# A change to a kernel

A Trainium2 kernel in raw Bass for eight cores. Each change is traced through the code before it is run; then its result is given, and at the end why.

## The inputs

From the reference program:

~~~python
D_MODEL = 1024
BATCH = 8
SEQ = 4096
DEPTH = 2
D_MIX = D_MODEL
D_FOURIER = D_MIX // 2
F_GROUPS = 4
F_GROUP_DIM = D_FOURIER // F_GROUPS
D_GLA_V = D_MIX - D_FOURIER
GLA_HEADS = 4
DV_HEAD = D_GLA_V // GLA_HEADS
DK_HEAD = DV_HEAD // 2
D_GLA_K = GLA_HEADS * DK_HEAD
GATE_RANK = 16
GATE_LOGIT_NORMALIZER = 16.0
CHUNK = 64
D_FF = -(-8 * D_MODEL // (3 * 256)) * 256
EPS = 1e-6
IN_SIZES = (D_FOURIER, D_GLA_K, D_GLA_K, D_GLA_V, D_GLA_V, GATE_RANK, GATE_RANK)
IN_COLS = sum(IN_SIZES)
IN_OFFSETS = tuple(int(o) for o in np.cumsum(IN_SIZES)[:-1])
def setup_inputs(seed: int = 0) -> dict:
    key = jax.random.key(seed)
    ks = jax.random.split(key, 16)
    nrm = lambda k, shape, scale: jax.random.normal(k, shape, jnp.float32) * scale
    gain = lambda k: 1.0 + 0.02 * jax.random.normal(k, (DEPTH, D_MODEL), jnp.float32)
    return {
        "x": jax.random.normal(ks[0], (BATCH, SEQ, D_MODEL), jnp.float32),
        "norm_mix_pre": gain(ks[1]),
        "w_in": nrm(ks[2], (DEPTH, D_MODEL, IN_COLS), D_MODEL ** -0.5),
        "w_alpha_fwd": nrm(ks[3], (DEPTH, GATE_RANK, D_GLA_K), GATE_RANK ** -0.5),
        "b_alpha_fwd": nrm(ks[4], (DEPTH, D_GLA_K), 0.1),
        "w_alpha_bwd": nrm(ks[5], (DEPTH, GATE_RANK, D_GLA_K), GATE_RANK ** -0.5),
        "b_alpha_bwd": nrm(ks[6], (DEPTH, D_GLA_K), 0.1),
        "gla_out_norm": 1.0 + 0.02 * jax.random.normal(ks[7], (DEPTH, DV_HEAD), jnp.float32),
        "w_out": nrm(ks[8], (DEPTH, D_MIX, D_MODEL), D_MIX ** -0.5),
        "norm_mix_post": gain(ks[9]),
        "norm_ffn_pre": gain(ks[10]),
        "w_ffn_gate": nrm(ks[11], (DEPTH, D_MODEL, D_FF), D_MODEL ** -0.5),
        "w_ffn_up": nrm(ks[12], (DEPTH, D_MODEL, D_FF), D_MODEL ** -0.5),
        "w_ffn_down": nrm(ks[13], (DEPTH, D_FF, D_MODEL), D_FF ** -0.5),
        "norm_ffn_post": gain(ks[14]),
    }
~~~

## The kernel

This version passes the check below. Parts that the changes do not touch are left out, as marked.

~~~python
import numpy as np
import ml_dtypes
import concourse.bass as bass
import concourse.mybir as mybir
from concourse.bass_utils import run_bass_kernel_spmd
F32 = mybir.dt.float32
BF16 = mybir.dt.bfloat16
AF = mybir.ActivationFunctionType
ALU = mybir.AluOpType
S = 4096
D = 1024
NT = S // 128
DFF = 2816
NF = DFF // 128
INC = 2080
EPS = 1e-6
DEPTH = 2
ARENA_COLS = 52736
FOLD = [(hf, j) for hf in range(2) for j in range(4)]
# ... lines 20 to 26 stand in the diff
        "square": (6, 9, 12, 15), "norm": (7, 10, 13, 16), "gate": (8, 11, 14, 17), "back": (9, 12, 15, 18)}
TURN, TAIL = 12, 33
DFT_AT = (0, 1, 3, 4, 6, 7, 9, 10, 12, 14, 15, 17, 18, 20, 21, 23, 24)
FOLD_AT = (26, 26, 27, 27, 28, 28, 30, 30)
FOLD_BANK = (0, 1, 2, 4, 5, 6, 0, 1)
SLOT = (0, 2, 1, 3)
class Sig:
    def __init__(self, nc, name, plan, step=1):
        self.name, self.step, self.n = name, step, 0
        self.sem = nc.alloc_semaphore(name)
        self.table = {}
        self.plan = plan.get(name)
    def __call__(self, *key):
        self.n += self.step
        self.table[key] = self.n
        return self.sem, self.step
    def at(self, *key):
        return self.step if self.plan is None else self.plan[key]
class Waits:
    def __init__(self, e):
        self.e, self.met = e, {}
    def wait_ge(self, sig, *key):
        v = sig.at(*key)
        if self.met.get(sig.name, 0) < v:
            self.met[sig.name] = v
            self.e.wait_ge(sig.sem, v)
def emit(nc, plan):
    sigs = {}
    def sig(name, step=1):
        sigs[name] = Sig(nc, name, plan, step)
        return sigs[name]
# ... lines 58 to 62 left out
    norm_mix_pre = dt_in("norm_mix_pre", [DEPTH, D])
    w_in = dt_in("w_in", [DEPTH, D, INC])
    w_af = dt_in("w_alpha_fwd", [DEPTH, 16, 256])
    b_af = dt_in("b_alpha_fwd", [DEPTH, 256])
    w_ab = dt_in("w_alpha_bwd", [DEPTH, 16, 256])
    b_ab = dt_in("b_alpha_bwd", [DEPTH, 256])
    gla_on = dt_in("gla_out_norm", [DEPTH, 128])
    w_out = dt_in("w_out", [DEPTH, D, D])
    norm_mix_post = dt_in("norm_mix_post", [DEPTH, D])
    norm_ffn_pre = dt_in("norm_ffn_pre", [DEPTH, D])
    w_gate = dt_in("w_ffn_gate", [DEPTH, D, DFF])
    w_up = dt_in("w_ffn_up", [DEPTH, D, DFF])
    w_down = dt_in("w_ffn_down", [DEPTH, DFF, D])
    norm_ffn_post = dt_in("norm_ffn_post", [DEPTH, D])
    c_ident = dt_in("c_ident", [128, 128], BF16)
    c_mz = dt_in("c_mz", [128, 4, 512], BF16)
    c_fw = dt_in("c_fw", [128, 4, 512], BF16)
    c_sgn = dt_in("c_sgn", [128, 1])
    c_alt = dt_in("c_alt", [128, 2], BF16)
    c_amul = dt_in("c_amul", [128, 4])
    c_dft0 = dt_in("c_dft0", [2, 1024, 512], BF16)
    c_dft1 = dt_in("c_dft1", [2, 1024, 1024], BF16)
    c_dft2 = dt_in("c_dft2", [2, 512, 512], BF16)
    c_tri = dt_in("c_tri", [2, 128, 128], BF16)
    y_out = nc.dram_tensor("y", [S, D], F32, kind="ExternalOutput").ap()
    def scratch(name, shape, dt):
        return nc.dram_tensor(name, shape, dt, kind="Internal").ap()
    xb_d = scratch("xb_d", [S, D], F32)
    q_d, k_d = (scratch(n, [8, 128, 1024], BF16) for n in ("q_d", "k_d"))
# ... lines 92 to 98 stand in the diff
    class Space:
        def __init__(self, lo, hi):
            self.p, self.hi = lo, hi
        def f32(self, cols, parts=128):
            a = self.p
            self.p += cols
            assert self.p <= self.hi, (self.p, self.hi)
            return arena[0:parts, a:a + cols]
        def bf16(self, cols, parts=128):
            a = self.p
            self.p += (cols + 1) // 2
            assert self.p <= self.hi, (self.p, self.hi)
            return arena[0:parts, a:self.p].bitcast(BF16)
        def ring(self, n, cols, dt=F32, parts=128):
            return [self.f32(cols, parts) if dt == F32 else self.bf16(cols, parts) for _ in range(n)]
    R1 = 1600
    sp = Space(0, R1)
    identb = sp.bf16(128)
    nw = sp.f32(16)
    wpost = sp.f32(1024)
    wonorm = sp.f32(2)
# ... lines 120 to 136 left out
    a_hTv = [h.rearrange("p (c t) -> p c t", c=8) for h in (sp.bf16(8 * 512), a_hT1)]
# ... lines 138 to 164 left out
    hb0 = [Space(a, a + 512).bf16(1024) for a in (FW0 + 512, FW0 + 1536, FW0 + 3072, FW0 + 3584)]
# ... lines 166 to 188 left out
    wdv = sp.bf16(NF * 1024).rearrange("p (c n) -> p c n", c=NF)
# ... lines 190 to 193 left out
    guv = [b.rearrange("p (u c n) -> p u c n", u=2, c=8) for b in sp.ring(3, 2 * 8 * 256, BF16)]
    e_hTv = sp.bf16(8 * 512).rearrange("p (c t) -> p c t", c=8)
    assert sp.p == YB_END + 8192
    uTv = sp.bf16(NF * 512).rearrange("p (f t) -> p f t", f=NF)
# ... lines 198 to 205 left out
    def tok(n):
        return slice(n * 128, (n + 1) * 128)
    def ss_col(l, what, tl):
        c = l * 128 + {"a": 0, "d": 32, "e": 64, "f": 96}[what] + tl
        return ss_all[:, c:c + 1]
    s_ident, s_const = sig("ident_in", 16), sig("const_in", 16)
    s_ss0 = sig("ss_cleared")
    s_sq = sig("act_sumsq")
    s_ms2 = sig("act_lnms")
    s_rms = sig("act_rinv")
    s_hb = sig("dve_hb")
    s_phase = sig("phase_end")
    s_x = dma_sigs("x_in", 4)
    s_w = dma_sigs("w_in", 5)
    s_wpa = sig("wpre_mix_in", 16)
    s_mz = sig("mz_in", 16)
    s_wfT = sig("pe_wfT")
    s_wfT_act, s_wfT_dve = sig("act_wfT"), sig("dve_wfT")
    s_wz = sig("pe_wz")
    s_wz_act, s_wz_dve = sig("act_wz"), sig("dve_wz")
# ... lines 226 to 231 stand in the diff
    s_pA_dve = sig("dve_proj_out")
    s_bf = sig("dve_bfly")
    s_ms, s_arms = sig("pool_meansq"), sig("pool_rinv")
    s_oq, s_ok, s_ov = (dma_sigs(n + "_stored", 2) for n in ("q", "k", "v"))
    s_oa = sig("a_stored", 16)
    s_osg, s_oof = sig("sg_stored", 16), sig("of_stored", 16)
    s_m0 = sig("mat0_in", 16)
    s_m2 = sig("mat2_in", 16)
    s_m1 = dma_sigs("mat1_in", 2)
    s_fw = sig("fw_in", 16)
    s_psF = sig("pe_wofold")
    s_wp_act = sig("act_wfold")
    s_psB = sig("pe_seqdft")
    s_yB_act = sig("act_seqdft_out")
    s_yB_dve = sig("dve_seqdft_out")
    s_cG, s_wal = sig("gla_const_in", 16), sig("walpha_in", 16)
    s_w0, s_q0 = sig("dve_walpha_zero"), sig("pool_qe_zero")
    s_ld = {n: sig(n + "_in", 16) for n in ("q", "k", "v", "a")}
    s_lsg, s_lof = dma_sigs("sg_in", 2), dma_sigs("of_in", 2)
    s_pl, s_pc, s_pt, s_ps, s_pk, s_po, s_pT = (sig("pe_" + n) for n in ("logit", "cum", "kturn", "score", "kv", "o", "yturn"))
# ... lines 252 to 256 left out
    s_wd = sig("wdown_in", 16)
    s_gc = sig("gu_cast", 16)
    s_gu = dma_sigs("gu_in", 3)
# ... lines 260 to 282 left out
    def due(table, what, k, g):
        return [g * len(table[what]) + m for m, place in enumerate(table[what]) if place == k]
    def decay_bank(dr, u):
        return bank[4 if dr == 0 or u < 2 else 4 + u if u < 4 else 1 + 2 * (u % 2)]
    def buffers(dr, u):
        if dr == 1 and u >= 2:
            return bw_at, 0
        return fw_at, u // 2 % 2 if dr == 0 else 1
    def unit_before(dr, u, n):
        if dr == 1 and u < n:
            dr, u = 0, u + 16
        return (dr, u - n) if u >= n else None
    def chunk_before(dr, ch, n):
        if dr == 1 and ch < n:
            dr, ch = 0, ch + NT
        return (dr, ch - n) if ch >= n else None
    def y_bank(ch):
        return bank[3 if ch < 4 else 4 + ch % 2].bitcast(BF16)
    def rows(g, j):
        return tok((7 - g) * 4 + j)
    def pos(dr, n):
# ... lines 304 to 309 stand in the diff
        return [u for u, place in enumerate(table) if place == k]
    def wout_out(l, u):
        return s_wp_act, l, u
    def wfT_out(l, c):
        return (s_wfT_act if c % 2 else s_wfT_dve), l, c
    def fold_bank(l, c):
        return bank[c % 4 + (4 if l == 0 else 0)]
    def wfT_bank(l, c):
        return fold_bank(l, c).bitcast(BF16)[:, c // 4 * 512:c // 4 * 512 + 512]
    def wz_out(l, c):
        return (s_wz_act if c % 2 else s_wz_dve), l, c
    def seq_out(l, u):
        return (s_yB_act if u % 2 else s_yB_dve), l, u
    SEQ = [(0, 2, 0), (0, 3, 0), (0, 0, 0), (0, 1, 0), (9, 0, 0)] + [(2, c, 0) for c in range(4)] + [(1, c, h) for c in range(4) for h in range(2)]
    def seq_sign(c):
        return -1.0 if c == 0 else sgn if c == 1 else 1.0
    def seq_pieces(u):
        r, c, h = SEQ[u]
        y, sg = YTs[:, c, :], seq_sign(c)
        if r == 0:
            return [(slice(0, 512), y[:, 0:2048:4], 1.0), (slice(511, 0, -1), y[:, 2052:4096:4], sg)]
# ... lines 331 to 337 left out
    def w_in_of(bi):
        lo, hi = WBLK[bi]
        return wa if bi == 4 else winv[:, :, lo:hi]
    def x0_in(l, j):
        return (s_x[j], 0, 0) if l == 0 else (s_rx, l - 1, "f", NT - 4 + j)
    def pe_prog(e):
        w = Waits(e)
        def project(l, t, k):
# ... lines 346 to 348 left out
            pb, hTv = bank[1 + n % 3], a_hTv[t % 2]
            for c in range(8):
                if k < 4:
                    i = e.matmul(pb, lhsT=winv[:, c, 512 + k * 128:640 + k * 128], rhs=hTv[:, c, :], start=c == 0, stop=c == 7)
                elif k < 16:
                    lo = (0, 1024, 1536)[k // 4 - 1]
                    i = e.matmul(pb, lhsT=hTv[:, c, tok(k % 4)], rhs=winv[:, c, lo:lo + 512], start=c == 0, stop=c == 7)
# ... lines 356 to 358 left out
        def fold_turn(l):
            w.wait_ge(s_w[0], l)
            for c in range(8):
                for g in range(4):
                    i = e.transpose(out=wfT_bank(l, c)[:, g * 128:(g + 1) * 128], in_=winv[:, c, g * 128:(g + 1) * 128], identity=identb)
# ... lines 364 to 391 left out
        def cum(l, dr, u):
# ... lines 393 to 395 left out
            for p in range(2):
                for n in range(2):
                    i = e.matmul(decay_bank(dr, u)[:, tok(p * 2 + n)], lhsT=B.lap[u % 2][:, n * 256 + p * 128:n * 256 + p * 128 + 128], rhs=tri[dr], start=True, stop=True)
            i.then_inc(*s_pc(l, dr, u))
        def turn_k(l, dr, u):
# ... lines 401 to 403 left out
            tp = bank[4].bitcast(BF16)
            for n in range(2):
                for p in range(2):
                    i = e.transpose(out=tp[:, tok(n * 2 + p)], in_=B.ke[u % 2][:, p, tok(n)], identity=identb)
            i.then_inc(*s_pt(l, dr, u))
        def score(l, dr, ch):
# ... lines 410 to 416 left out
            for p in range(2):
                i = e.matmul(bank[5][:, p * 256:(p + 1) * 256], lhsT=B.ke[u % 2][:, p, tok(n)], rhs=B.qe[u % 2][:, p * 2 + n, :, :], start=True, stop=True)
            i.then_inc(*s_ps(l, dr, ch))
        def kv(l, dr, u):
# ... lines 421 to 426 left out
            for n in range(2):
                v = B.v[slot][:, pos(dr, u) * 2 + n, :]
                for h in range(4):
                    i = e.matmul(bank[6][(h % 2) * 64:(h % 2) * 64 + 64, tok(n * 2 + h // 2)], lhsT=B.kt[u % len(B.kt)][:, n * 256 + h * 64:n * 256 + h * 64 + 64], rhs=v[:, tok(h)], start=True, stop=True)
            i.then_inc(*s_pk(l, dr, u))
        def out(l, dr, ch):
# ... lines 433 to 444 left out
            for h in range(4):
                i = e.matmul(bank[7][:, tok(h)], lhsT=B.att[ch % 2][:, tok(h)], rhs=v[:, tok(h)], start=True, stop=ch == 0)
                if ch >= 1:
                    i = e.matmul(bank[7][:, tok(h)], lhsT=B.qe[u % 2][:, h // 2 * 2 + n, h % 2, :], rhs=state[dr][1][ch % 2][:, tok(h // 2)], start=False, stop=True)
# ... lines 449 to 454 left out
            for u in due(places, "turn", k, g):
                turn_k(l, dr, u)
            for ch in due(places, "score", k, g):
                score(l, dr, ch)
            for u in due(places, "kv", k, g):
                kv(l, dr, u)
            for ch in due(places, "out", k, g):
                out(l, dr, ch)
            for ch in due(places, "back", k, g):
                if dr == 1:
                    turn_y(l, ch)
        def turn_y(l, ch):
            w.wait_ge(s_y, l, ch)
            if 1 <= ch < 4:
                w.wait_ge(s_yg, l, ch - 1)
            elif ch >= 6:
                w.wait_ge(s_yg, l, ch - 2)
            for h in range(4):
                i = e.transpose(out=y_bank(ch)[:, tok(h)], in_=(g_y if ch >= 4 else g_y0)[:, tok(h)], identity=identb)
            i.then_inc(*s_pT(l, ch))
# ... lines 475 to 482 stand in the diff
                    if t == 0 and k % 4 == 0 and k != 4:
                        w.wait_ge(s_w[max(1, k // 4)], l)
                    if t == 0 and k == 4 and l == 0:
                        fold_turn(0)
                        fold_mul(0)
                    project(l, t, k)
                    if t > 0:
                        attend(l, 0, t - 1, k, AT17)
            def transform(u):
                w.wait_ge(s_bf, l, "y", 7)
                r, c, h = SEQ[u]
                if u >= 3:
                    w.wait_ge(*seq_out(l, u - 3))
                pb = bank[u % 3]
                cs = slice(c * 128, (c + 1) * 128)
                if r == 0:
                    w.wait_ge(s_m0, l, 1)
                    for t in range(8):
                        i = e.matmul(pb, lhsT=zq[:, t, 2, cs], rhs=m0v[0 if c >= 2 else 1][:, t, :], start=t == 0, stop=t == 7 and c != 1)
                    if c == 1:
                        for t in range(8):
                            i = e.matmul(pb, lhsT=y0n[:, t, :], rhs=m0v[0][:, t, :], start=False, stop=t == 7)
                elif r == 9:
                    for n, src in enumerate((None, 2, 3)):
                        for t in range(8):
                            lhs = y0n[:, t, :] if src is None else zq[:, t, 2, src * 128:(src + 1) * 128]
# ... lines 509 to 520 left out
            def fold_out(u):
# ... lines 522 to 534 left out
                for g in gs:
                    i = e.matmul(bank[FOLD_BANK[u]], lhsT=fw[:, g, j * 128:(j + 1) * 128], rhs=woutv[:, g, hf * 512:(hf + 1) * 512], start=g == gs[0], stop=g == gs[-1])
# ... lines 537 to 547 left out
            def outproj(g, j):
# ... lines 549 to 551 left out
                elif g > 0:
                    w.wait_ge(s_u, l, (g - 1) * NF + 20 + j)
                w.wait_ge(s_yg, l, g * 4 + 3)
                w.wait_ge(*((s_ytg, l, g) if g else (s_ytg0, l)))
                for hf in range(2):
                    hs = slice(hf * 512, (hf + 1) * 512)
                    for c in range(8):
                        src = ygv[:, c - 4, tok(j)] if c >= 4 else ytg[:, c, tok(j)]
                        i = e.matmul(bank[(j % 2) * 2 + hf], lhsT=src, rhs=woutv[:, c, hs], start=c == 0, stop=c == 7)
                i.then_inc(*s_psD(l, tl))
            def turn_h(j):
                tp = bank[(4, 5, 0, 2)[j]].bitcast(BF16)
                if j >= 2:
                    w.wait_ge(s_rt1, l, "d", j)
                w.wait_ge(s_hb, l, "e", j)
                for c in range(8):
                    i = e.transpose(out=tp[:, c * 128:(c + 1) * 128], in_=r_hb[j % 2][:, c * 128:(c + 1) * 128], identity=identb)
                i.then_inc(*s_tr(l, j))
            def down(g, j):
# ... lines 571 to 574 left out
                for hf in range(2):
                    for f in range(NF):
                        i = e.matmul(bank[b0 + hf], lhsT=uTv[:, f, j * 128:(j + 1) * 128], rhs=wdv[:, f, hf * 512:(hf + 1) * 512], start=f == 0, stop=f == NF - 1)
# ... lines 578 to 588 left out
            for g in range(8):
                w.wait_ge(s_hTe, l, g, 3)
                for f in range(NF):
                    pg, pu = bank[(f % 2) * 2], bank[1 + (f % 2) * 2]
                    n = g * NF + f
                    pr = g * NP + f // 2
                    wv, fs = guv[pr % 3], slice((f % 2) * 128, (f % 2) * 128 + 128)
                    w.wait_ge(s_gu[pr % 3], l, pr)
# ... lines 597 to 614 left out
                nxt = g + 1 < 8
                if nxt:
                    outproj(g + 1, 0)
                    outproj(g + 1, 1)
                w.wait_ge(s_u, l, g * NF + NF - 1)
                w.wait_ge(s_wd, l, NF - 1)
                down(g, 0)
                if nxt:
# ... lines 623 to 632 left out
                if not nxt and l + 1 < DEPTH:
                    fold_turn(l + 1)
                down(g, 3)
            if l + 1 < DEPTH:
# ... lines 637 to 642 left out
    def act_prog(e):
        w = Waits(e)
        def sumsq(l, what, tl, src, junk):
            col = ss_col(l, what, tl)
            e.activation(out=junk, in_=src, func=AF.Square, accum_out=col).then_inc(*s_sq(l, what, tl))
# ... lines 648 to 674 left out
        def keep_o(l, ch):
# ... lines 676 to 679 left out
            e.copy(out=ofst[:, ch % 4, :], in_=bank[7]).then_inc(*s_of(l, 0, ch))
        def square_o(l, ch):
            w.wait_ge(s_os, l, 1, ch)
            e.activation(out=bank[7], in_=os_of(ch), func=AF.Square).then_inc(*s_osq(l, ch))
# ... lines 684 to 689 left out
                if dr == 0:
                    keep_o(l, ch)
            for ch in due(places, "square", k, g):
                if dr == 1:
                    square_o(l, ch)
        e.dma_start(out=wpost, in_=norm_mix_pre[0:1, :].to_broadcast([128, 1024])).then_inc(*s_wpa(0))
        w.wait_ge(s_ss0)
        def sq_a(l, t, j):
            hb = a_hb[j] if t else hb0[j]
            if t == 0:
                w.wait_ge(*x0_in(l, j))
            else:
                w.wait_ge(s_x[j], l, t)
            if t >= 2:
                w.wait_ge(s_hT[j], l, t - 1)
            e.activation(out=hb, in_=a_xt[j] if t else xs[j], func=AF.Square, accum_out=ss_col(l, "a", t * 4 + j)).then_inc(*s_sq(l, "a", t * 4 + j))
        def put_wfT(l, c):
            w.wait_ge(s_wfT, l, 7)
            e.copy(out=wfT[:, c, :], in_=wfT_bank(l, c)).then_inc(*s_wfT_act(l, c))
        def put_wz(l, c):
            w.wait_ge(s_wz, l, c)
# ... lines 711 to 716 stand in the diff
        for l in range(DEPTH):
            e.dma_start(out=nwv[:, l, :], in_=norm_ffn_pre[l].rearrange("(c p) -> p c", p=128), allow_slow_non_contiguous=True).then_inc(*s_const("ffn", l))
            e.dma_start(out=wonorm[:, l:l + 1], in_=gla_on[l].rearrange("(p o) -> p o", o=1), allow_slow_non_contiguous=True).then_inc(*s_const(6 + l))
        w.wait_ge(s_const, 7)
        for l in range(DEPTH):
            def evict(t, k):
                n = t * 17 + k
                w.wait_ge(s_psA, l, n)
                src = bank[1 + n % 3]
                if k in (1, 3):
                    st, used, kept = ((fw_at.q, s_qe, s_oq), (fw_at.k, s_ke, s_ok))[k // 2]
                    if t >= 2:
                        w.wait_ge(used, l, 0, t * 2 - 3)
                        w.wait_ge(kept[t % 2], l, t - 2)
                    i = e.activation(out=st[t % 2][:, :, 1, :], in_=src.rearrange("p (f t) -> p f t", f=2), func=AF.Copy, scale=0.125 if k == 1 else 1.0)
                elif k < 8:
                    i = e.copy(out=zq[:, t % 2 * 4 + k - 4, SLOT[t // 2], :], in_=src)
                elif k < 12:
                    if t >= 2:
                        w.wait_ge(s_po, l, 0, t * 4 - 5)
                        w.wait_ge(s_ov[t % 2], l, t - 2)
                    i = e.copy(out=fw_at.v[t % 2][:, k - 8, :], in_=src)
                else:
                    if t > 0:
                        w.wait_ge(s_osg, l, t - 1)
                    i = e.activation(out=sgst[:, k - 12, :], in_=src, func=AF.Silu)
# ... lines 743 to 756 left out
            def fold_wout(u):
                hf, j = FOLD[u]
                w.wait_ge(s_psF, l, u // 4 * 4 + 3)
                e.copy(out=woutv[:, j, hf * 512:(hf + 1) * 512], in_=bank[FOLD_BANK[u]]).then_inc(*s_wp_act(l, u))
            for k in range(TAIL):
                for u in placed(DFT_AT, k):
                    if u % 2:
                        w.wait_ge(s_psB, l, u)
                        for cols, out, sign in seq_pieces(u):
                            i = e.activation(out=out, in_=bank[u % 3][:, cols], func=AF.Copy, scale=sign)
# ... lines 767 to 800 left out
            for g in range(8):
                for f in range(NF):
                    n = g * NF + f
# ... lines 804 to 806 left out
                    e.activation(out=r_sg[f % 2], in_=bank[(f % 2) * 2], func=AF.Silu).then_inc(*s_silu(l, n))
                    if g + 1 < 8:
                        attend(l, 1, g + 1, f, AT22)
                nxt = g + 1 < 8
                w.wait_ge(s_u, l, g * NF + NF - 1)
                if nxt:
# ... lines 813 to 817 left out
                if nxt:
# ... lines 819 to 823 left out
                ahead = not nxt and l + 1 < DEPTH
# ... lines 825 to 846 left out
    def dve_prog(e):
# ... lines 848 to 877 left out
        def keep_k(l, dr, u):
# ... lines 879 to 884 left out
            e.tensor_copy(out=B.kt[u % n], in_=bank[4].bitcast(BF16)[:, 0:512]).then_inc(*s_kt(l, dr, u))
        def mask_att(l, dr, ch):
# ... lines 887 to 892 left out
            e.tensor_tensor(out=h4(B.att[ch % 2]), in0=h4(bank[5]), in1=tri[dr].unsqueeze(1).to_broadcast([128, 4, 128]), op=ALU.mult).then_inc(*s_att(l, dr, ch))
        def advance(l, dr, ch):
# ... lines 895 to 898 left out
            kvs = bank[6][:, n * 256:(n + 1) * 256]
            if ch == 0:
                e.tensor_copy(out=U, in_=kvs).then_inc(*s_U(l, dr, ch))
            else:
                w.wait_ge(s_U, l, dr, ch - 1)
                old = dec[(ch - 1) // 2 % 4]
                for p in range(2):
                    c = p * 2 + pos(dr, ch - 1)
                    i = e.scalar_tensor_tensor(out=U[:, tok(p)], in0=U[:, tok(p)], scalar=old[:, c:c + 1], in1=kvs[:, tok(p)], op0=ALU.mult, op1=ALU.add)
                i.then_inc(*s_U(l, dr, ch))
            if ch + 1 < NT:
# ... lines 910 to 912 left out
                for p in range(2):
                    c = p * 2 + n
                    i = e.tensor_scalar(out=prev[(ch + 1) % 2][:, tok(p)], in0=U[:, tok(p)], scalar1=dec[u % 4][:, c:c + 1], scalar2=None, op0=ALU.mult)
                i.then_inc(*s_prev(l, dr, ch + 1))
        def sum_o(l, ch):
# ... lines 918 to 927 left out
            e.tensor_tensor(out=os_of(ch), in0=bank[7], in1=o, op=ALU.add).then_inc(*s_os(l, 1, ch))
        def reduce_o(l, ch):
# ... lines 930 to 932 left out
            e.reduce_sum(out=g_ss[ch % 2], in_=h4(bank[7]), axis=mybir.AxisListType.X).then_inc(*s_red(l, ch))
        def gate_o(l, ch):
# ... lines 935 to 944 left out
            for h in range(4):
                i = e.scalar_tensor_tensor(out=y[:, tok(h)], in0=os_of(ch)[:, tok(h)], scalar=g_ss[ch % 2][:, h:h + 1], in1=sg[:, tok(h)], op0=ALU.mult, op1=ALU.mult)
            i.then_inc(*s_y(l, ch))
        def keep_y(l, ch):
# ... lines 949 to 951 left out
            e.tensor_scalar(out=ygv[:, :, tok(tile_of(1, ch))], in0=h4(y_bank(ch)[:, 0:512]), scalar1=wonorm[:, l:l + 1], scalar2=None, op0=ALU.mult).then_inc(*s_yg(l, ch))
# ... lines 953 to 959 left out
            for ch in due(places, "state", k, g):
                advance(l, dr, ch)
            if dr == 1:
                for ch in due(places, "out", k, g):
                    sum_o(l, ch)
                for ch in due(places, "norm", k, g):
                    reduce_o(l, ch)
                for ch in due(places, "gate", k, g):
                    gate_o(l, ch)
                for ch in due(places, "back", k, g):
                    keep_y(l, ch)
        def norm_a(l, t, j):
            tl = t * 4 + j
            w.wait_ge(s_arms, l, tl)
            w.wait_ge(s_wpa, l)
            e.scalar_tensor_tensor(out=a_hb[j] if t else hb0[j], in0=a_xt[j] if t else xs[j], scalar=ss_col(l, "a", tl), in1=wpost, op0=ALU.mult, op1=ALU.mult).then_inc(*s_hb(l, "a", tl))
        def put_wfT(l, c):
            w.wait_ge(s_wfT, l, 7)
            e.tensor_copy(out=wfT[:, c, :], in_=wfT_bank(l, c)).then_inc(*s_wfT_dve(l, c))
        def put_wz(l, c):
            w.wait_ge(s_wz, l, c)
# ... lines 981 to 986 stand in the diff
                w.wait_ge(s_psA, l, n)
                src = bank[1 + n % 3]
                if k in (0, 2):
                    st, used, kept = ((fw_at.q, s_qe, s_oq), (fw_at.k, s_ke, s_ok))[k // 2]
                    if t >= 2:
                        w.wait_ge(used, l, 0, t * 2 - 3)
                        w.wait_ge(kept[t % 2], l, t - 2)
                    i = e.tensor_scalar(out=st[t % 2][:, :, 0, :], in0=src.rearrange("p (f t) -> p f t", f=2), scalar1=0.125 if k == 0 else 1.0, scalar2=None, op0=ALU.mult)
                elif k < 8:
                    i = e.tensor_copy(out=zq[:, t % 2 * 4 + k - 4, SLOT[t // 2], :], in_=src)
                elif k < 12:
                    if t >= 2:
                        w.wait_ge(s_po, l, 0, t * 4 - 5)
                        w.wait_ge(s_ov[t % 2], l, t - 2)
                    i = e.tensor_copy(out=fw_at.v[t % 2][:, k - 8, :], in_=src)
                else:
                    if t >= 2:
                        w.wait_ge(s_pl, l, 0, t * 2 - 3)
                    if t >= 1:
                        w.wait_ge(s_oa, l, t - 1)
                    w.wait_ge(s_const, 7)
                    e.tensor_scalar(out=fw_at.a[t % 2], in0=src, scalar1=amul[:, 0:1], scalar2=amul[:, 1:2], op0=ALU.mult, op1=ALU.add)
                    i = e.tensor_scalar(out=ab, in0=src, scalar1=amul[:, 2:3], scalar2=amul[:, 3:4], op0=ALU.mult, op1=ALU.add)
# ... lines 1010 to 1046 left out
            w.wait_ge(s_hb, l, "a", 3)
# ... lines 1048 to 1067 left out
            for k in range(TAIL):
                for u in placed(DFT_AT, k):
                    if u % 2 == 0:
                        w.wait_ge(s_psB, l, u)
                        if SEQ[u][0] == 9:
                            e.memset(YTs[:, 0, 2048:2049], 0.0)
                            i = e.tensor_copy(out=YTs[:, 1:4, 2048], in_=bank[u % 3][:, 0:3])
                        else:
                            for cols, out, sign in seq_pieces(u):
                                i = e.tensor_scalar(out=out, in0=bank[u % 3][:, cols], scalar1=sign, scalar2=None, op0=ALU.mult)
# ... lines 1078 to 1089 left out
            def norm_x(g, j):
# ... lines 1091 to 1094 left out
                e.tensor_scalar(out=r_hb[j % 2], in0=xs[tl % 7], scalar1=col, scalar2=None, op0=ALU.mult).then_inc(*s_hb(l, "e", tl))
            def put_h(g, j):
                place = e_hTv[:, :, tok(j)]
                if g == 0:
# ... lines 1099 to 1101 left out
                    turned = bank[(4, 5, 0, 2)[j]].bitcast(BF16).rearrange("p (c t) -> p c t", c=8)
# ... lines 1103 to 1122 left out
            for g in range(8):
                for f in range(NF):
                    n = g * NF + f
# ... lines 1126 to 1129 left out
                    e.tensor_tensor(out=uTv[:, f, :], in0=bank[1 + (f % 2) * 2], in1=r_sg[f % 2], op=ALU.mult).then_inc(*s_u(l, n))
                    if g + 1 < 8:
                        attend(l, 1, g + 1, f, AT22)
                nxt = g + 1 < 8
                if nxt:
# ... lines 1135 to 1139 left out
                if nxt:
# ... lines 1141 to 1147 left out
                if nxt:
                    put_h(g + 1, 2)
                    put_h(g + 1, 3)
                ahead = not nxt and l + 1 < DEPTH
# ... lines 1152 to 1171 left out
    def pool_prog(e):
# ... lines 1173 to 1178 left out
            got(w, l, dr, u // 2, "k")
            w.wait_ge(s_Ek, l, dr, u)
            old = unit_before(dr, u, 2)
            if old:
                w.wait_ge(s_pt, l, *old)
                w.wait_ge(s_ps, l, old[0], old[1] * 2 + 1)
            k, Ek = B.k[slot][:, pos(dr, u), :, :], B.Ek[u % len(B.Ek)].rearrange("p (g t) -> p g t", g=2)
            e.tensor_tensor(out=B.ke[u % 2], in0=k, in1=Ek, op=ALU.mult).then_inc(*s_ke(l, dr, u))
        def power_o(l, ch):
            ss = g_ss[ch % 2]
            w.wait_ge(s_red, l, ch)
            e.tensor_scalar(out=ss, in0=ss, scalar1=1.0 / 128, scalar2=EPS, op0=ALU.mult, op1=ALU.add).then_inc(*s_oms(l, ch))
            w.wait_ge(s_oms, l, ch)
            e.tensor_tensor(out=ss, in0=ss, in1=mhalf.to_broadcast([128, 4]), op=ALU.pow).then_inc(*s_rs(l, ch))
        def load_walpha(l, dr):
            w.wait_ge(s_w0, l, dr)
            for i in range(4):
                e.dma_start(out=wal[dr][i * 32 + dr * 16:i * 32 + dr * 16 + 16, :], in_=(w_af, w_ab)[dr][l]).then_inc(*s_wal(l, dr, i))
            row = (112, 96)[dr]
            e.dma_start(out=wal[dr][row:row + 1, :], in_=(b_af, b_ab)[dr][l:l + 1, :]).then_inc(*s_wal(l, dr, "bias"))
        def zero_q(l, dr):
# ... lines 1200 to 1212 stand in the diff
            col = ss_col(l, "a", tl)
            w.wait_ge(s_sq, l, "a", tl)
# ... lines 1215 to 1223 stand in the diff
            zero_q(l, 0)
            for t in range(8):
                if t > 0:
                    scale_k(l, 0, t * 2 - 2)
                if t < 7:
                    for k in range(4):
                        w.wait_ge(*proj_out(l, t * 17 + k))
                    e.dma_start(out=q_d[t].rearrange("p (f g t) -> p f g t", f=2, g=2), in_=fw_at.q[t % 2]).then_inc(*s_oq[t % 2](l, t))
                    e.dma_start(out=k_d[t].rearrange("p (f g t) -> p f g t", f=2, g=2), in_=fw_at.k[t % 2]).then_inc(*s_ok[t % 2](l, t))
                if t + 1 < 8:
                    for j in range(4):
                        power_a(l, t + 1, j)
                if t > 0:
                    scale_k(l, 0, t * 2 - 1)
                if t < 7:
                    for k in range(8, 12):
                        w.wait_ge(*proj_out(l, t * 17 + k))
                    e.dma_start(out=v_d[t].rearrange("p (j n) -> p j n", j=4), in_=fw_at.v[t % 2]).then_inc(*s_ov[t % 2](l, t))
                    w.wait_ge(*proj_out(l, t * 17 + 15))
                    e.dma_start(out=sg_d[t].rearrange("p (j n) -> p j n", j=4), in_=sgst).then_inc(*s_osg(l, t))
                    w.wait_ge(*proj_out(l, t * 17 + 16))
                    e.dma_start(out=a_d[t], in_=ab).then_inc(*s_oa(l, t))
# ... lines 1246 to 1253 stand in the diff
            e.dma_start(out=wpost, in_=norm_mix_post[l:l + 1, :].to_broadcast([128, 1024])).then_inc(*s_wpd(l))
            scale_k(l, 0, 14)
# ... lines 1256 to 1261 stand in the diff
                        scale_k(l, 1, u)
                    for ch in due(AT17, "norm", k - TURN, 0):
                        power_o(l, ch)
            for t in (5, 6):
                for sg in (s_oq, s_ok, s_ov):
                    w.wait_ge(sg[t % 2], l, t)
# ... lines 1268 to 1274 stand in the diff
            def load_x(g, j):
                tl = g * 4 + j
                if tl >= 7:
                    w.wait_ge(s_xo[tl % 7], l, tl - 7)
                e.dma_start(out=xs[tl % 7], in_=x_src[rows(g, j), :]).then_inc(*s_xd[tl % 7](l, tl))
            def store_x(g, j):
                tl = g * 4 + j
                w.wait_ge(s_rx, l, "f", tl)
                e.dma_start(out=x_fin[rows(g, j), :], in_=xs[tl % 7]).then_inc(*s_xo[tl % 7](l, tl))
            for j in range(4):
                load_x(0, j)
            scale_k(l, 1, 2)
            scale_k(l, 1, 3)
            w.wait_ge(s_psD, l, 3)
            for c in range(NF):
                e.dma_start(out=wdv[:, c, :], in_=w_down[l, c * 128:(c + 1) * 128, :]).then_inc(*s_wd(l, c))
            for g in range(8):
                nxt = g + 1 < 8
                if nxt:
                    w.wait_ge(s_psD, l, g * 4 + 3)
# ... lines 1295 to 1300 stand in the diff
                if ahead:
                    load_w_in(l + 1)
                store_x(g, 0)
                if nxt:
                    load_x(g + 1, 3)
                store_x(g, 1)
                if ahead:
                    power_a(l + 1, 0, 0)
                if g + 2 < 8:
                    scale_k(l, 1, g * 2 + 4)
                    scale_k(l, 1, g * 2 + 5)
                store_x(g, 2)
                if ahead:
                    power_a(l + 1, 0, 1)
                store_x(g, 3)
                if ahead:
                    power_a(l + 1, 0, 2)
                    power_a(l + 1, 0, 3)
            for tl in range(NT - 7, NT):
                w.wait_ge(s_xo[tl % 7], l, tl)
            w.wait_ge(s_wd, l, NF - 1)
            phase_end(e, w, "pool", l, "D")
    def sp_prog(e):
        w = Waits(e)
        def turn_x(l, t):
            for j in range(4):
                w.wait_ge(s_hb, l, "a", t * 4 + j)
                if t >= 2:
                    w.wait_ge(s_psA, l, (t - 2) * 17 + 16)
                e.dma_start_transpose(out=a_hTv[t % 2][:, :, tok(j)], in_=a_hb[j] if t else hb0[j]).then_inc(*s_hT[j](l, t))
        e.dma_start(out=identb, in_=c_ident).then_inc(*s_ident())
# ... lines 1332 to 1338 stand in the diff
            x_src, x_fin = x_of(l)
# ... lines 1340 to 1346 stand in the diff
                if t + 1 < 8:
                    load_x(t + 1)
                if t + 1 < 8:
                    turn_x(l, t + 1)
                if t == 1:
                    w.wait_ge(*wz_out(l, 6))
                    w.wait_ge(*wz_out(l, 7))
                    w.wait_ge(s_hb, l, "a", 3)
                    for ab in range(2):
                        e.dma_start(out=m0v[ab], in_=c_dft0[ab].rearrange("(t p) k -> p t k", p=128)).then_inc(*s_m0(l, ab))
            def load_aqk(g):
                if g > 0:
                    w.wait_ge(s_pl, l, 1, g * 2 - 1)
                    w.wait_ge(s_qe, l, 1, g * 2 - 1)
                    w.wait_ge(s_ke, l, 1, g * 2 - 1)
                e.dma_start(out=bw_at.a[0], in_=a_d[7 - g]).then_inc(*s_ld["a"](l, g))
                e.dma_start(out=bw_at.k[0], in_=k_d[7 - g].rearrange("p (f g t) -> p f g t", f=2, g=2)).then_inc(*s_ld["k"](l, g))
                e.dma_start(out=bw_at.q[0], in_=q_d[7 - g].rearrange("p (f g t) -> p f g t", f=2, g=2)).then_inc(*s_ld["q"](l, g))
            def load_v(g):
                if g > 0:
                    w.wait_ge(s_po, l, 1, g * 4 - 1)
# ... lines 1368 to 1391 left out
            for c in range(4):
                store_spectrum(c)
            e.dma_start(out=ytg, in_=YTs[:, :, 3584:4096]).then_inc(*s_ytg0(l))
            phase_end(e, w, "sp", l, "B")
            load_aqk(1)
            e.dma_start(out=wpost_f, in_=norm_ffn_post[l:l + 1, :].to_broadcast([128, 1024])).then_inc(*s_wpf(l))
            w.wait_ge(s_gc, l, 7, 1)
            w.wait_ge(s_yts, l, 3)
            w.wait_ge(s_ytg0, l)
            for pr in range(8 * NP):
                g, n = pr // NP, pr % NP
                if n == 3 and g + 1 < 8:
                    load_v(g + 1)
                    for ch in (g * 4 + 4, g * 4 + 5):
                        load_of(ch)
                        load_sg(ch)
                if n == 4 and g + 2 < 8:
                    load_aqk(g + 2)
                if n in (7, 8) and g + 1 < 8:
                    load_of(g * 4 + n - 1)
                if n in (8, 10) and g + 1 < 8:
# ... lines 1413 to 1419 stand in the diff
                        w.wait_ge(s_up, l, g * NF - 1)
                        e.dma_start_transpose(out=e_hTv[:, :, tok(j)], in_=r_hb[j % 2]).then_inc(*s_ht[j](l, g))
            if l + 1 < DEPTH:
                w.wait_ge(s_psD, l, NT - 1)
                e.dma_start(out=mz, in_=c_mz).then_inc(*s_mz(l + 1))
                w.wait_ge(s_rt1, l, "d", NT - 1)
                e.dma_start(out=wpost, in_=norm_mix_pre[l + 1:l + 2, :].to_broadcast([128, 1024])).then_inc(*s_wpa(l + 1))
                turn_x(l + 1, 0)
            phase_end(e, w, "sp", l, "D")
    with nc.Block() as block:
        block.tensor(pe_prog)
        block.scalar(act_prog)
        block.vector(dve_prog)
        block.gpsimd(pool_prog)
        block.sync(sp_prog)
    return {n: s.table for n, s in sigs.items()}
def build_program():
    plan = emit(bass.Bass("TRN2", target_bir_lowering=False), {})
    nc = bass.Bass("TRN2", target_bir_lowering=False)
    emit(nc, plan)
    return nc
# ... lines 1441 to 1496 left out
~~~

## The check

Each version is built for the chip and then run in the instruction-level simulator with its race detector on. The run must end, and the outputs must be finite and agree with the reference within bounds. A version can fail by a data race, a semaphore race, a deadlock, NaN or inf, wrong values, a read of memory that it has not written, or a refusal by the build. The simulator fills memory that was never written with NaN and refuses most reads of bytes that still belong to an earlier tile.

## Change 1, to the kernel above

~~~diff
--- before.py
+++ after.py
@@ -20,7 +20,6 @@
 FOLD_G = [(0, 1, 2), (0, 1, 2, 3), (0, 1), (2, 3)]
 WBLK = [(0, 512), (512, 1024), (1024, 1536), (1536, 2048), (2048, 2080)]
 NP = NF // 2
-GU_CAST = [[(i // 2, i % 2) for i in range(16) if t == min(i // 2, 6 - (15 - i) // 3)] for t in range(8)]
 AT17 = {"logit": (0, 6), "cum": (2, 8), "turn": (5, 11), "kv": (7, 13), "state": (7, 9, 13, 15), "score": (5, 7, 11, 13), "out": (8, 10, 14, 16),
         "square": (8, 10, 14, 16), "norm": (9, 11, 15, 17), "gate": (10, 12, 16, 18), "back": (11, 13, 17, 20)}
 AT22 = {"logit": (), "cum": (), "turn": (2, 6), "kv": (4, 8), "state": (4, 6, 9, 12), "score": (2, 4, 7, 10), "out": (5, 8, 11, 14),
@@ -92,7 +91,7 @@
     v_d, sg_d, of_d = (scratch(n, [8, 128, 2048], BF16) for n in ("v_d", "sg_d", "of_d"))
     a_d = scratch("a_d", [8, 128, 512], BF16)
     yt_d = scratch("yt_d", [4, 128, S], BF16)
-    gu_d = scratch("gu_d", [NP, 128, 2, 8, 256], BF16)
+    gu_d = [scratch(n, [NP, 128, 2, 8, 256], BF16) for n in ("gu0_d", "gu1_d")]
     arena = nc.alloc_sbuf_tensor("arena", [128, ARENA_COLS], F32)
     psum = nc.alloc_psum_tensor("psum", [128, 4096], F32)
     bank = [psum[:, b * 512:(b + 1) * 512] for b in range(8)]
@@ -226,6 +225,7 @@
     s_yb0 = sig("pool_yb_zero")
     s_tr = sig("pe_tr")
     s_hT = dma_sigs("x_turned", 4)
+    s_tr0, s_h0d, s_h0a = sig("pe_first_turned"), sig("dve_first_hT"), sig("act_first_hT")
     s_ht, s_hTe = dma_sigs("h_turned", 4), sig("dve_hT")
     s_psA = sig("pe_proj")
     s_pA_act = sig("act_proj_out")
@@ -304,6 +304,8 @@
         return n % 2 if dr == 0 else 1 - n % 2
     def tile_of(dr, ch):
         return pos(dr, ch // 2) * 2 + pos(dr, ch)
+    def first_turned(j):
+        return bank[4 + j].bitcast(BF16).rearrange("p (c t) -> p c t", c=8)
     def os_of(ch):
         return g_os[ch % 2] if ch >= 4 else bf_g[ch % 2]
     def placed(table, k):
@@ -475,8 +477,17 @@
         w.wait_ge(s_ident)
         for l in range(DEPTH):
             for t in range(8):
-                for j in range(4):
-                    w.wait_ge(s_hT[j], l, t)
+                if l == 0 and t == 0:
+                    for j in range(4):
+                        w.wait_ge(s_hb, 0, "a", j)
+                        for c in range(8):
+                            i = e.transpose(out=bank[4 + j].bitcast(BF16)[:, c * 128:(c + 1) * 128], in_=hb0[j][:, c * 128:(c + 1) * 128], identity=identb)
+                        i.then_inc(*s_tr0(j))
+                    w.wait_ge(s_h0d, 2)
+                    w.wait_ge(s_h0a, 3)
+                else:
+                    for j in range(4):
+                        w.wait_ge(s_hT[j], l, t)
                 if t == 1:
                     w.wait_ge(s_const, 7)
                 for k in range(17):
@@ -711,6 +722,9 @@
             e.copy(out=winv[:, c, 0:512], in_=fold_bank(l, c)).then_inc(*s_wz_act(l, c))
         for j in range(4):
             sq_a(0, 0, j)
+        for j in (1, 3):
+            w.wait_ge(s_tr0, j)
+            e.copy(out=a_hTv[0][:, :, tok(j)], in_=first_turned(j)).then_inc(*s_h0a(j))
         e.dma_start(out=sgn, in_=c_sgn).then_inc(*s_const("sgn"))
         e.dma_start(out=alt, in_=c_alt).then_inc(*s_const("alt"))
         e.dma_start(out=amul, in_=c_amul).then_inc(*s_const("amul"))
@@ -981,6 +995,9 @@
             e.tensor_copy(out=winv[:, c, 0:512], in_=fold_bank(l, c)).then_inc(*s_wz_dve(l, c))
         for j in range(4):
             norm_a(0, 0, j)
+            if j % 2:
+                w.wait_ge(s_tr0, j - 1)
+                e.tensor_copy(out=a_hTv[0][:, :, tok(j - 1)], in_=first_turned(j - 1)).then_inc(*s_h0d(j - 1))
         for l in range(DEPTH):
             def evict(t, k):
                 n = t * 17 + k
@@ -1200,13 +1217,11 @@
             for b in range(2):
                 i = e.memset((fw_at, bw_at)[dr].qe[b], 0.0)
             i.then_inc(*s_q0(l, dr))
-        def load_w_in(l):
+        def load_w_in(l, blocks=range(5)):
             if l > 0:
                 w.wait_ge(s_up, l - 1, 8 * NF - 1)
-            for n, bi in enumerate((1, 0, 2, 3, 4) if l == 0 else range(5)):
+            for bi in blocks:
                 lo, hi = WBLK[bi]
-                if l == 0 and n == 1:
-                    w.wait_ge(s_x[3], 0, 0)
                 e.dma_start(out=w_in_of(bi), in_=w_in[l, :, lo:hi].rearrange("(c p) n -> p c n", p=128)).then_inc(*s_w[bi](l))
         def power_a(l, t, j):
             tl = t * 4 + j
@@ -1215,9 +1230,15 @@
             e.tensor_scalar(out=col, in0=col, scalar1=1.0 / D, scalar2=EPS, op0=ALU.mult, op1=ALU.add).then_inc(*s_ms(l, tl))
             w.wait_ge(s_ms, l, tl)
             e.tensor_tensor(out=col, in0=col, in1=mhalf, op=ALU.pow).then_inc(*s_arms(l, tl))
-        load_w_in(0)
+        def cast_gu(l, c):
+            for n, src in enumerate((w_gate, w_up)):
+                e.dma_start(out=gu_d[l][:, :, n, c, :].rearrange("f p n -> p f n"), in_=src[l, c * 128:(c + 1) * 128, :].rearrange("p (f n) -> p f n", f=NP)).then_inc(*s_gc(l, c, n))
+        load_w_in(0, (1,))
+        w.wait_ge(s_x[1], 0, 0)
+        load_w_in(0, (0,))
         for j in range(4):
             power_a(0, 0, j)
+        load_w_in(0, (2, 3, 4))
         for l in range(DEPTH):
             e.memset(y0n, 0.0).then_inc(*s_yb0(l))
             load_walpha(l, 0)
@@ -1246,8 +1267,8 @@
                 if t > 0:
                     w.wait_ge(s_of, l, 0, t * 4 - 1)
                     e.dma_start(out=of_d[t - 1].rearrange("p (j n) -> p j n", j=4), in_=ofst).then_inc(*s_oof(l, t - 1))
-                for c, n in GU_CAST[t]:
-                    e.dma_start(out=gu_d[:, :, n, c, :].rearrange("f p n -> p f n"), in_=(w_gate, w_up)[n][l, c * 128:(c + 1) * 128, :].rearrange("p (f n) -> p f n", f=NP)).then_inc(*s_gc(l, c, n))
+                if l == 0 and t > 0:
+                    cast_gu(0, t - 1)
             load_walpha(l, 1)
             e.dma_start(out=fw, in_=c_fw).then_inc(*s_fw(l))
             w.wait_ge(s_hb, l, "a", NT - 1)
@@ -1256,6 +1277,8 @@
             w.wait_ge(s_psB, l, 3)
             e.dma_start(out=woutv, in_=w_out[l].rearrange("(c p) n -> p c n", p=128)).then_inc(*s_wo(l))
             scale_k(l, 0, 15)
+            if l == 0:
+                cast_gu(0, 7)
             for k in range(TAIL):
                 if k >= TURN:
                     for u in due(AT17, "cum", k - TURN, 0):
@@ -1268,7 +1291,6 @@
             w.wait_ge(s_oa, l, 6)
             w.wait_ge(s_osg, l, 6)
             w.wait_ge(s_oof, l, 6)
-            w.wait_ge(s_gc, l, 7, 1)
             phase_end(e, w, "pool", l, "B")
             zero_q(l, 1)
             x_src, x_fin = x_of(l)
@@ -1295,6 +1317,11 @@
                     e.dma_start(out=ytg, in_=yt_d[:, :, (6 - g) * 512:(7 - g) * 512].rearrange("c p s -> p c s")).then_inc(*s_ytg(l, g + 1))
                     for j in range(3):
                         load_x(g + 1, j)
+                if l + 1 < DEPTH:
+                    if g == 0:
+                        w.wait_ge(s_wd, l, NF - 1)
+                    cast_gu(l + 1, g)
+                if nxt:
                     for ch in range(g * 4 + 4, g * 4 + 8):
                         power_o(l, ch)
                 ahead = not nxt and l + 1 < DEPTH
@@ -1332,7 +1359,6 @@
         for j in range(4):
             e.dma_start(out=xs[j], in_=x_in[tok(j), :]).then_inc(*s_x[j](0, 0))
         e.dma_start(out=mz, in_=c_mz).then_inc(*s_mz(0))
-        turn_x(0, 0)
         for dr in range(2):
             e.dma_start(out=tri[dr], in_=c_tri[dr]).then_inc(*s_cG(dr))
         for l in range(DEPTH):
@@ -1340,7 +1366,7 @@
             def load_x(t):
                 for j in range(4):
                     tl = t * 4 + j
-                    if t >= 2:
+                    if t >= 2 or l == 0:
                         w.wait_ge(s_hb, l, "a", tl - 4)
                     e.dma_start(out=a_xt[j], in_=x_src[tok(tl), :]).then_inc(*s_x[j](l, t))
             for t in range(8):
@@ -1413,7 +1439,7 @@
                     load_sg(g * 4 + 2 + n // 2)
                 if pr >= 3:
                     w.wait_ge(s_up, l, (pr - 3) * 2 + 1)
-                e.dma_start(out=guv[pr % 3], in_=gu_d[pr % NP]).then_inc(*s_gu[pr % 3](l, pr))
+                e.dma_start(out=guv[pr % 3], in_=gu_d[l][pr % NP]).then_inc(*s_gu[pr % 3](l, pr))
                 if n == 2 and g > 0:
                     for j in range(4):
                         w.wait_ge(s_hb, l, "e", g * 4 + j)
~~~

### Trace

1. Hunks in order.
- `GU_CAST` is deleted.
- `gu_d` becomes two DRAM tensors, one per layer.
- New semaphores `s_tr0`, `s_h0d`, `s_h0a`; new helper `first_turned(j)` on banks 4 to 7.
- PE at l=0, t=0: 32 transposes of `hb0` into banks 4 to 7, then two waits instead of `s_hT`.
- ACT copies tiles 1 and 3 into `a_hTv[0]`; DVE copies tiles 0 and 2.
- Pool: `load_w_in` takes blocks, ordered 1, 0, then 2, 3, 4 after `power_a`; its wait is now `s_x[1]`.
- Pool: `cast_gu`, called at t=1..7 and after `scale_k(l, 0, 15)` for layer 0, and in layer 0's D loop for layer 1. The wait `s_gc, l, 7, 1` is removed from Pool.
- SP: `turn_x(0, 0)` removed, `load_x` waits also at l=0, t=1, and `guv` loads read `gu_d[l]`.

2. Shapes of the first turn. Eight 128x128 bf16 transposes give 1024 bf16 per partition, which is 2 KiB, exactly one bank. `first_turned(j)` is [128, 8, 128] and the destination `a_hTv[0][:, :, tok(j)]` is [128, 8, 128]. The output dtype equals the input dtype, and VectorE and ScalarE may read bf16 from PSUM. Operands are legal.

3. Do the startup waits form a cycle? PE waits `s_hb(0,"a",0)`, which comes after `norm_a(0,0,0)`. DVE runs norms 0 and 1, then waits `s_tr0(0)`; PE needs only hb 0 for that. DVE runs norms 2 and 3, then waits `s_tr0(2)`. ACT finishes all four `sq_a` before waiting `s_tr0(1)` (value 2) and `s_tr0(3)` (value 4). `power_a` needs only the squares. Keys 0 and 2 give `s_h0d` values 1 and 2; keys 1 and 3 give `s_h0a` values 1 and 2, so PE's waits on keys 2 and 3 are both for value 2. No cycle.

4. Can banks 4 to 7 be overwritten early? `fold_turn(0)` uses `fold_bank`, banks 4 to 7 at l=0, but PE has already passed `w.wait_ge(s_h0d, 2)` and `w.wait_ge(s_h0a, 3)`. While a copy reads bank 4+j, PE writes other banks. `hb0` is read before the matmuls whose `s_psA` releases the evictions. These accesses are ordered.

5. Does a wait on a missing `s_hT` key remain? `sq_a` asks for `s_hT[j](l, t-1)` only at t>=2, so the smallest key is (0,1). PE asks for it outside l=0, t=0. The (1,0) turn is still issued at the end of SP's layer 0. Before (0,2) is issued, `sq_a(0,2,j)` has waited for (0,1), because SP needs `s_hb(0,"a",8+j)`. That chain holds.

6. `s_x[j]` carries (0,0) and then (0,1). Deleting `turn_x(0,0)` took away SP's waits on `s_hb`; the added `or l == 0` restores one per j. Pool's wait on `s_x[1]` precedes `power_a(0,0,1)`, which precedes `norm_a(0,0,1)`, which precedes SP's reload on `s_x[1]`. Ordered. Whether `a_xt` overlays a different `xs` slot lies in omitted lines.

7. Weights: k=0 waits `s_w[1]`, `fold_turn` waits `s_w[0]`, k=8, 12, 16 wait `s_w[2..4]`. All five blocks are still loaded. Putting 2, 3, 4 behind `power_a` blocks nothing, since the squares do not need them.

8. Cast coverage: layer 0 casts c=0..6 at t=1..7 and c=7 afterwards; layer 1 casts c=g for g=0..7. Each writes both n, so every byte of both tensors is written. Layer 0's SP wait `s_gc, 0, 7, 1` has value 16 × 16 = 256; layer 1's has 512.

9. What separates layer 0's casts from layer 1's on the one semaphore `s_gc`? Formerly Pool itself waited for 256 before phase B ended, so no layer 1 increment could start before layer 0's full count. That line is gone. Pool now issues `cast_gu(0, 7)` and goes on. Its later printed waits concern, among others, `s_oa`, `s_osg`, `s_oof`, `s_psD`, `s_wd` and scale inputs, none of them `s_gc`. At g=0 it waits `s_wd(0, 21)`, a different semaphore, and issues `cast_gu(1, 0)` with two more +16 on `s_gc`.

10. Does that `s_wd` wait imply that cast (0,7) has landed? Both are DMAs from the Pool queue, issued in that order. The Trainium skill's DMA page says that data completion is not ordered by the same engine or queue, and that two in-flight DMAs sharing a semaphore can let a wait pass on the later one's increments. So with (0,7,1) partly done, say at 250, layer 1's engines can lift the count to 256.

11. Is SP's wait for 256 perhaps always over before `cast_gu(1, 0)`? SP reaches it after `load_aqk(1)` and the `wpost_f` load. Pool's `scale_k(l, 1, 2)` needs the k data of `load_aqk(1)`, but that DMA is issued before SP's `s_gc` wait, not after it. `s_psD(0,3)` hangs on `s_yg`, `s_ytg0` and the output weights in the printed lines, not on `s_gu`. `phase_end` for B comes before SP's wait, and its body is omitted. No printed line puts SP's wait ahead of layer 1's increments. Usually SP will have passed by then, but only by timing.

12. Consequence: SP may start `guv` from `gu_d[0]` on a count made up of other increments, with a layer 0 slice still in flight. Splitting `gu_d` removes the overwrite of the tensor but not the shared count. Elsewhere the code gives each DMA in flight its own semaphore (`s_x`, `s_gu`, `s_hT`) or waits for a total before reuse; here neither holds.

13. Rest: layer 1's final wait at 512 needs all 32 casts, so it is sound. The cast placed ahead of `power_o` only delays Pool, since `s_wd` completes without it.

14. Weighing: the start-up turn looks closed on all sides. The remaining fault is `s_gc`, whose 256 can be met by layer 0's or layer 1's DMAs, unordered with SP's wait. A semaphore race report is expected; a pass remains possible if the simulator treats one queue's DMAs as completing in order.

Verdict before the run: it fails with a semaphore race (chance of passing: 36 in 100).

### Result

The version passed the check. It also gave the right result on a Trainium2 chip.

## Why change 1 passed

A near version failed with a semaphore race:

~~~text
SemaphoreRace: Activation (I-17411) waits for semaphore $108 x_in0 >= 16, which can be met by SP (I-28016) (incremented it to 16) and also by SP (I-28023) (incremented it to 32): on hardware the wait may pass after either.
~~~

From that version to this one:

~~~diff
--- before.py
+++ after.py
@@ -1367,5 +1367,5 @@
                 for j in range(4):
                     tl = t * 4 + j
-                    if t >= 2:
+                    if t >= 2 or l == 0:
                         w.wait_ge(s_hb, l, "a", tl - 4)
                     e.dma_start(out=a_xt[j], in_=x_src[tok(tl), :]).then_inc(*s_x[j](l, t))
~~~

The risky spot is `s_x[j]`, which carries both the first `xs[j]` load and the `a_xt[j]` load of t=1. The change deletes `turn_x(0, 0)`, and with it SP's waits on `s_hb`. The line `if t >= 2 or l == 0:` restores them: at t=1, `tl - 4` is j, so the second load follows `s_hb(0, "a", j)`. That increment follows `s_arms`, Pool's `power_a`, and `sq_a`, which has already passed its wait for 16. Pool's own `w.wait_ge(s_x[1], 0, 0)` is covered through `power_a(0, 0, 1)`.

Without that line the message shows `x_in0 >= 16` being met by the increment to 16 or to 32; I-17411 is likely `sq_a(0, 0, 0)`.

The reused `s_gc` is also safe. `w.wait_ge(s_wd, l, NF - 1)` asks for 22 × 16 = 352, all of it. On the Trainium skill's DMA page every one of the 16 engines posts +1 for a software-generated DMA, and that write lands only after the engine's earlier writes. Layer 0's casts were queued earlier on Pool, so 256 is complete before `cast_gu(1, 0)` is issued. That the detector reasons this way is likely; no run isolates it.

The trace in hindsight. Step 10 went wrong: "Does that `s_wd` wait imply that cast (0,7) has landed?" It applied the rule about two DMAs in flight sharing a semaphore, and assumed an engine could finish its `s_wd` increments with its older cast pending. The wait is for the full total, so all 16 engines must have posted, each with a strongly ordered write behind its earlier cast data and increments. The printed `if g == 0: w.wait_ge(s_wd, l, NF - 1)`, directly before `cast_gu(l + 1, g)`, showed this.

Step 9 is right that `s_wd` is "a different semaphore", but the wait for its full total still separates the two layers' counts. Step 12's claims that a layer 0 slice may still be in flight and that "neither holds", and step 14's statement that layer 1's DMAs can meet the 256, fall with step 10, and so does the forecast. Step 11 is right that no printed line puts SP's wait ahead of layer 1's increments, but that order is not needed: 256 is already reached by layer 0 alone. Step 6 correctly closed the real risk on `s_x`, and the count of 256 in step 8 stands.

To carry over. When a change removes waits between two DMAs that share a semaphore, look for a remaining chain that orders the second issue after the first's waiter or after the increments that the waiter counted. For Pool-issued DMAs, also check whether a full-count wait on a later DMA of that queue already proves the earlier one complete.
